# A change to a kernel

A Trainium2 kernel in raw Bass. Each change is traced through the code before it is run; then its result is given, and at the end why.

## The inputs

From the reference program:

~~~python
D_MODEL = 1024
BATCH = 1
SEQ = 1024
DEPTH = 1
DEC_BATCH = 1
DEC_SEQ = 2048
PAST_LEN = 128
D_MIX = D_MODEL
D_ATT = D_MIX // 2
D_POOL = D_MIX - D_ATT
N_HEADS = 8
QK_NOPE = 64
QK_ROPE = 32
V_DIM = D_ATT // N_HEADS
Q_LORA = 384
KV_LORA = 256
ROPE_THETA = 10000.0
Q_BLOCK = 128
POOL_WINDOWS = (2, 4, 8, 16)
N_POOL_GROUPS = len(POOL_WINDOWS)
POOL_GROUP = D_POOL // N_POOL_GROUPS
N_EXPERTS = 16
CAPACITY_FACTOR = 2
EXPERT_FF = 1024
D_IN = Q_LORA + KV_LORA + QK_ROPE + D_POOL
N_MOD = 6
EPS = 1e-6
kernel_name = "hymba_mla_pool_ec_moe_adaln_encoder"
_drawn_inputs = setup_inputs
def setup_inputs(seed: int = 0) -> dict:
    key = jax.random.key(seed)
    ks = jax.random.split(key, 20)
    f32 = jnp.float32
    L = DEPTH
    def nrm(k, shape, scale):
        return jax.random.normal(k, shape, f32) * scale
    mod_offset = jnp.array([0.0, 0.0, 1.0, 0.0, 0.0, 1.0], f32)[None, :, None]
    b_ada = (nrm(ks[5], (L, N_MOD, D_MODEL), 0.02) + mod_offset).reshape(L, N_MOD * D_MODEL)
    return {
        "x_prompt": nrm(ks[0], (BATCH, SEQ, D_MODEL), 1.0),
        "x_sample": nrm(ks[1], (DEC_BATCH, DEC_SEQ, D_MODEL), 1.0),
        "c_prompt": nrm(ks[2], (BATCH, D_MODEL), 1.0),
        "c_sample": nrm(ks[3], (DEC_BATCH, D_MODEL), 1.0),
        "w_ada": nrm(ks[4], (L, D_MODEL, N_MOD * D_MODEL), 0.1 * D_MODEL ** -0.5),
        "b_ada": b_ada,
        "w_in": nrm(ks[6], (L, D_MODEL, D_IN), D_MODEL ** -0.5),
        "q_norm_g": 1.0 + nrm(ks[7], (L, Q_LORA), 0.02),
        "kv_norm_g": 1.0 + nrm(ks[8], (L, KV_LORA), 0.02),
        "w_uq": nrm(ks[9], (L, Q_LORA, N_HEADS * (QK_NOPE + QK_ROPE)), Q_LORA ** -0.5),
        "w_ukv": nrm(ks[10], (L, KV_LORA, N_HEADS * (QK_NOPE + V_DIM)), KV_LORA ** -0.5),
        "w_pool": nrm(ks[11], (L, N_POOL_GROUPS, POOL_GROUP, POOL_GROUP), POOL_GROUP ** -0.5),
        "pool_scale": 1.0 + nrm(ks[12], (L, D_POOL), 0.1),
        "w_out": nrm(ks[13], (L, D_MIX, D_MODEL), D_MIX ** -0.5),
        "w_router": nrm(ks[14], (L, D_MODEL, N_EXPERTS), D_MODEL ** -0.5),
        "w_gate": nrm(ks[15], (L, N_EXPERTS, D_MODEL, EXPERT_FF), D_MODEL ** -0.5),
        "w_up": nrm(ks[16], (L, N_EXPERTS, D_MODEL, EXPERT_FF), D_MODEL ** -0.5),
        "w_down": nrm(ks[17], (L, N_EXPERTS, EXPERT_FF, D_MODEL), EXPERT_FF ** -0.5),
        "final_norm_g": 1.0 + nrm(ks[18], (D_MODEL,), 0.02),
    }
def setup_inputs(seed=0):
    import zlib
    import numpy as np
    out = dict(_drawn_inputs(seed))
    spreads = {}
    factors = {'q_norm_g': 8.0, 'kv_norm_g': 8.0, 'final_norm_g': 8.386, 'pool_scale': 5.114}
    for name, (base, spread) in spreads.items():
        noise = np.random.default_rng([zlib.crc32(name.encode()), seed]).standard_normal(out[name].shape)
        drawn = base * np.exp(spread * noise) if base else spread * noise
        out[name] = __import__('jax').numpy.asarray(drawn.astype(out[name].dtype))
    for name, factor in factors.items():
        out[name] = (out[name] * factor).astype(out[name].dtype)
    return out
~~~

## The kernel

This version passes the check below. Parts that the changes do not touch are left out, as marked.

~~~python
from contextlib import ExitStack
import numpy as np
import concourse.bass as bass
from concourse import mybir
F32 = mybir.dt.float32
F32R = mybir.dt.float32r
BF16 = mybir.dt.bfloat16
I32 = mybir.dt.int32
ALU = mybir.AluOpType
ACT = mybir.ActivationFunctionType
AX = mybir.AxisListType.X
P = 128
BANK = 512
D = 1024
KD = D // P
SEQS = (1024, 2048)
STARTS = (0, 1024)
TOKENS = sum(SEQS)
TILES = TOKENS // P
TILE0 = (0, SEQS[0] // P)
QL, KVL, ROPE, DP = 384, 256, 32, 512
D_IN = QL + KVL + ROPE + DP
HEADS, NOPE, VD = 8, 64, 64
QK = NOPE + ROPE
KQ, KKV = QL // P, KVL // P
KC = KQ + KKV
E = 16
FF = 1024
KF = FF // P
# ... lines 30 to 33 left out
QUADS, QUAD = 4, 32
def sequence(sem, start=0):
    count = [start]
# ... lines 37 to 41 left out
class Pools:
    before, used = [], []
    def __init__(self, nc, ctx, stage):
        self.nc, self.ctx, self.stage = nc, ctx, stage
        Pools.before, Pools.used = Pools.used, []
    def sb(self, name, shape, dt=F32):
        return self.ctx.enter_context(self.nc.sbuf_tensor(f"{self.stage}_{name}", shape, dt))
    def ps(self, name, shape=(P, BANK), dt=F32):
        return self.ctx.enter_context(self.nc.psum_tensor(f"{self.stage}_{name}", list(shape), dt))
    def sem(self, name):
        s = self.ctx.enter_context(self.nc.semaphore(f"{self.stage}_{name}"))
        Pools.used.append(s.num)
        return s
    def clear_last(self, pool):
        nums = sorted(Pools.before)
        while nums:
            n = 1
            while n < len(nums) and nums[n] == nums[0] + n:
# ... lines 60 to 154 stand in the diff
        junk = m.sb("junk", [P, 2, D])
        zjunk = m.sb("zjunk", [P, QL + KVL])
        hf = m.sb("hf", [P, 2, 2, T])
        hh = m.sb("hh", [P, 2, KD, T], F32R)
        hl = m.sb("hl", [P, 2, KD, T], F32R)
        rope = m.sb("rope", [P, TILES, 2, ROPE])
# ... lines 161 to 166 left out
        ct = m.sb("ct", [P, 2, 2, KC * P], F32R)
        krt = m.sb("krt", [ROPE, 2, 2, P], F32R)
        eps = m.sb("eps", [P, 1])
        t_ps = [m.ps(f"t_ps{i}") for i in range(2)]
# ... lines 171 to 177 stand in the diff
        rope_loaded = m.sem("rope_loaded")
        eps_set = m.sem("eps_set")
        x_squared = m.sem("x_squared")
# ... lines 181 to 186 left out
        h_lo_done = m.sem("h_lo_done")
# ... lines 188 to 195 left out
        u_stored = [m.sem(f"u_stored{i}") for i in range(2)]
        ct_ready = m.sem("ct_ready")
        ct_hi_done = m.sem("ct_hi_done")
# ... lines 199 to 206 stand in the diff
                g = group(b)
# ... lines 208 to 229 stand in the diff
                sp.wait_ge(ct_lo_done, n + 1)
                sp.dma_start(w["s_ct"][n].rearrange("p (l c) -> p l c", l=2),
# ... lines 232 to 237 stand in the diff
        @block.gpsimd
        def _(pool):
            m.clear_last(pool)
            for b in range(NB):
                pool.wait_ge(x_rstd, b + 1)
                for j in range(TB):
                    nc.gpsimd.tensor_scalar(x[:, b % 2, j, :], x[:, b % 2, j, :], ms[:, b, j:j + 1], None,
                                            ALU.mult).then_inc(x_normed, 1)
# ... lines 246 to 253 stand in the diff
                    if TB * b + j >= 2:
                        act.wait_ge(x_squared, TB * b + j - 1)
                    sq = nc.scalar.activation(junk[:, j % 2], x[:, b % 2, j, :], ACT.Square, scale=float(D) ** -0.5,
# ... lines 257 to 259 left out
                nc.scalar.activation(ms[:, b, :], ms[:, b, :], ACT.Sqrt, bias=eps[:, 0:1]).then_inc(x_std, 1)
            def modulate(b, c):
                i = KD // 2 * b + c
                act.wait_ge(xt_ready, i + 1)
                if i >= 2:
# ... lines 265 to 270 stand in the diff
                    nc.scalar.activation(hf[:, c % 2, a, :], t_ps[c % 2][:, a * T:(a + 1) * T], ACT.Identity,
                                         bias=keep["modc"][:, g, k:k + 1],
                                         scale=keep["modc"][:, g, KD + k:KD + k + 1]).then_inc(h_full, 1)
                act.wait_ge(h_full, 2 * (i + 1))
                nc.scalar.activation(hh[:, b % 2, 2 * c:2 * c + 2, :], hf[:, c % 2], ACT.Copy).then_inc(h_hi_done, 1)
            def latent_stats(n):
# ... lines 277 to 286 left out
                nc.scalar.activation(zms[:, n, :], zms[:, n, :], ACT.Sqrt, bias=eps[:, 0:1]).then_inc(z_std, 1)
            def latent_high(n):
                act.wait_ge(ct_ready, n + 1)
                if n >= 2:
                    act.wait_ge(ct_stored[n % 2], 32 * (n // 2))
# ... lines 292 to 307 stand in the diff
                        stats(b + 2)
                    if b + 1 < NB:
                        modulate(b + 1, 2 * j)
                    latent_stats(TB * b + j)
                    if b + 1 < NB:
                        modulate(b + 1, 2 * j + 1)
                    latent_high(TB * b + j)
# ... lines 315 to 320 stand in the diff
            def h_low(b, c):
                dve.wait_ge(h_hi_done, KD // 2 * b + c + 1)
                nc.vector.tensor_tensor(hl[:, b % 2, 2 * c:2 * c + 2, :], hf[:, c % 2],
                                        hh[:, b % 2, 2 * c:2 * c + 2, :].bitcast(F32),
# ... lines 325 to 341 stand in the diff
                    n = TB * b + j
                    if j == 1 and b + 2 < NB:
                        invert(b + 2)
                    if b + 1 < NB:
                        h_low(b + 1, 2 * j)
# ... lines 347 to 356 left out
                    nc.vector.tensor_tensor(kr[:, n, H:ROPE], tmp[:, 0, H:ROPE], tmp[:, 1, 0:H],
                                            ALU.add).then_inc(roped, 1)
# ... lines 359 to 363 left out
                    nc.vector.tensor_scalar(zr[:, n % 2, 0:QL], q_ps[:, 0:QL], zms[:, n, 0:1], None,
                                            ALU.mult).then_inc(z_normed, 1)
                    nc.vector.tensor_scalar(zr[:, n % 2, QL:QL + KVL], kv_ps[:, 0:KVL], zms[:, n, 1:2], None,
# ... lines 367 to 372 stand in the diff
                    nc.vector.tensor_copy(ut[:, n % 2].rearrange("p g t -> p (g t)"), u_ps[n % 2][:, :]
# ... lines 374 to 379 stand in the diff
                                            krt[:, n % 2, 0, :].bitcast(F32), ALU.subtract).then_inc(ct_lo_done, 1)
        @block.tensor
        def _(pe):
            def turn(b, c):
# ... lines 384 to 388 left out
                for a in range(2):
                    k = 2 * c + a
                    for j in range(TB):
                        mm = nc.tensor.transpose(t_ps[c % 2][:, (a * TB + j) * P:(a * TB + j + 1) * P],
                                                 x[:, b % 2, j, k * P:(k + 1) * P], keep["ident"][:, :])
                mm.then_inc(xt_ready, 1)
            def product(out, a_hi, a_lo, b_hi, b_lo, k):
# ... lines 396 to 403 stand in the diff
                    if n:
                        pe.wait_ge(z_normed, 2 * n)
# ... lines 406 to 424 stand in the diff
                        c0 = QL + KVL + ROPE + (j * UG + i) * P
                        for k in range(KD):
                            mm = product(u_ps[n % 2][:, i * T:(i + 1) * T], wh[:, k, c0:c0 + P], wl[:, k, c0:c0 + P],
                                         hh[:, b % 2, k, :], hl[:, b % 2, k, :], k)
                    mm.then_inc(u_ready, 1)
# ... lines 430 to 435 stand in the diff
                    pe.wait_ge(roped, 2 * (n + 1))
                    mm = nc.tensor.transpose(c_ps[1][0:ROPE, P:2 * P], kr[:, n, :], keep["ident"][:, :])
                    mm.then_inc(ct_ready, 1)
def latent_proj(nc, w, keep):
    TB = BANK // P
    NB = TILES // TB
# ... lines 442 to 444 left out
    BANKS = 8
    SLOTS = NQ + RT + KT + VT
# ... lines 447 to 455 left out
    PER = len(ORDER)
    SIMPLE = [i for i, (kind, _) in enumerate(ORDER) if kind in "kqv"]
    SLOT = {"q": 0, "r": NQ, "k": NQ + RT, "v": NQ + RT + KT}
    with ExitStack() as ctx:
# ... lines 460 to 468 left out
        ct = m.sb("ct", [P, 2, TB, 2, KC * P], F32R)
# ... lines 470 to 477 left out
        ps = [m.ps(f"ps{i}") for i in range(BANKS)]
# ... lines 479 to 481 left out
        tabs_in = m.sem("tabs_in")
        ct_in = [m.sem(f"ct_in{i}") for i in range(2)]
        w_hi_done = m.sem("w_hi_done")
        w_lo_done = m.sem("w_lo_done")
# ... lines 486 to 499 left out
        block = ctx.enter_context(nc.Block())
# ... lines 501 to 534 left out
        def _(pool):
# ... lines 536 to 538 left out
            def set_pads(n):
                first, last = ends_of(n)
# ... lines 541 to 547 left out
            for n, (g, c, o) in enumerate(JOBS):
# ... lines 549 to 552 left out
                for lev in range(1, c + 1):
                    r = 1 << (lev - 1)
                    lo, hi = 2 * r, SPAN + 2 * PAD - 2 * r + 1
                    src, dst = sums[:, (lev - 1) % 2], sums[:, lev % 2]
# ... lines 557 to 563 left out
                first, last = ends_of(n)
# ... lines 565 to 585 left out
        def _(sp):
            sp.dma_start(kvraw[:], w["w_ukv"][0].rearrange("(k p) n -> p k n", p=P)).then_inc(kv_in, 16)
            for name, k0, ks in (("q_norm_g", 0, KQ), ("kv_norm_g", KQ, KKV)):
                sp.dma_start(gain[:, k0:k0 + ks], w[name][0].rearrange("(k p) -> p k", p=P),
                             allow_slow_non_contiguous=True).then_inc(gain_in, 16)
            def load(b):
# ... lines 592 to 608 left out
            for i in range(P // ROPE):
                sp.dma_start(cos[i * ROPE:(i + 1) * ROPE, :], w["k_rope_t"][0:ROPE, :]).then_inc(tabs_in, 16)
                sp.dma_start(sin[i * ROPE:(i + 1) * ROPE, :], w["k_rope_t"][ROPE:, :]).then_inc(tabs_in, 16)
            sp.dma_start(edge[:].rearrange("p a b -> p (a b)"), w["k_edge"].partition_broadcast(P)).then_inc(edge_in, 16)
# ... lines 613 to 751 left out
def attention(nc, w, keep, g):
    S = SEQS[g]
    NT = S // P
# ... lines 755 to 759 left out
    PER = NG * NT
    RING = 4
# ... lines 762 to 815 left out
        block = ctx.enter_context(nc.Block())
# ... lines 817 to 901 left out
                    mm = nc.tensor.transpose(m_ps[MB - 1][0:1, c * P:(c + 1) * P], nmx[:, c:c + 1], keep["ident"][:, :])
# ... lines 903 to 1097 left out
        wraw = m.sb("wraw", [P, KD, D])
# ... lines 1099 to 1101 left out
        tabs_in = m.sem("tabs_in")
        w_in = [m.sem(f"w_in{i}") for i in range(KD)]
        w_scaled = m.sem("w_scaled")
        w_hi_done = m.sem("w_hi_done")
        w_lo_done = m.sem("w_lo_done")
        f_hi_done = m.sem("f_hi_done")
        f_lo_done = m.sem("f_lo_done")
        turned = m.sem("turned")
        turned_copied = m.sem("turned_copied")
        folded = m.sem("folded")
        block = ctx.enter_context(nc.Block())
        @block.sync
        def _(sp):
            sp.dma_start(wp[:], w["w_pool"][0].rearrange("g c d -> c g d")).then_inc(tabs_in, 16)
            sp.dma_start(scale[:, :], w["pool_scale"][0].rearrange("(g p) -> p g", p=P),
                         allow_slow_non_contiguous=True).then_inc(tabs_in, 16)
            for k in (*range(KA, KD), *range(KA)):
                sp.dma_start(wraw[:, k], w["w_out"][0][k * P:(k + 1) * P, :]).then_inc(w_in[k], 16)
        @block.gpsimd
        def _(pool):
            m.clear_last(pool)
            pool.wait_ge(tabs_in, 32)
            for g in range(KA):
                pool.wait_ge(w_in[KA + g], 16)
                if g >= 2:
                    pool.wait_ge(folded, g - 1)
                nc.gpsimd.tensor_scalar(scaled[:, g % 2], wraw[:, KA + g], scale[:, g:g + 1], None, ALU.mult).then_inc(w_scaled, 1)
# ... lines 1129 to 1132 left out
                mm = nc.tensor.transpose(t_ps[:, g * P:(g + 1) * P], wp[:, g, :], keep["ident"][:, :])
# ... lines 1134 to 1144 left out
        def _(act):
            def w_high(k):
                act.wait_ge(w_in[k], 16)
                nc.scalar.activation(keep["wo_h"][:, k, :], wraw[:, k, :], ACT.Copy).then_inc(w_hi_done, 1)
            act.wait_ge(turned, 1)
            nc.scalar.activation(wpt[:].rearrange("p g c -> p (g c)"), t_ps[:, :], ACT.Copy).then_inc(turned_copied, 1)
            for g in range(KA):
                act.wait_ge(folded, g + 1)
                nc.scalar.activation(keep["wo_h"][:, KA + g, :], y_ps[g % 2][:].rearrange("p c n -> p (c n)"),
                                     ACT.Copy).then_inc(f_hi_done, 1)
                w_high(g)
        @block.vector
        def _(dve):
            for g in range(KA):
                dve.wait_ge(f_hi_done, g + 1)
                nc.vector.tensor_tensor(keep["wo_l"][:, KA + g, :], y_ps[g % 2][:].rearrange("p c n -> p (c n)"),
                                        keep["wo_h"][:, KA + g, :].bitcast(F32), ALU.subtract).then_inc(f_lo_done, 1)
                dve.wait_ge(w_hi_done, g + 1)
                nc.vector.tensor_tensor(keep["wo_l"][:, g, :], wraw[:, g, :], keep["wo_h"][:, g, :].bitcast(F32),
                                        ALU.subtract).then_inc(w_lo_done, 1)
# ... lines 1165 to 1170 left out
        wh, wl = keep["wo_h"], keep["wo_l"]
# ... lines 1172 to 1189 left out
        tabs_in = m.sem("tabs_in")
# ... lines 1191 to 1210 left out
        block = ctx.enter_context(nc.Block())
# ... lines 1212 to 1318 left out
            def modulate(r, g):
                for u in range(2):
                    act.wait_ge(xn_done, 2 * r + u + 1)
                    act.dma_start(w["s_xn"][bass.ds(r * 2 * P + u * P, P), :], xn[:, u, :]).then_inc(xn_stored[u], 16)
                for k in range(KD):
                    act.wait_ge(xn_turned, KD // 2 * r + k // 2 + 1)
                    if k == 0 and (not isinstance(r, int) or r >= 1):
                        act.wait_ge(logits_ready, r)
                    nc.scalar.activation(h2[:, k, :], x_ps[:, k // 2 % 2, k % 2 * 2 * P:(k % 2 + 1) * 2 * P],
                                         ACT.Identity, bias=keep["modc"][:, g, 3 * KD + k:3 * KD + k + 1],
                                         scale=keep["modc"][:, g, 4 * KD + k:4 * KD + k + 1]).then_inc(h2_done, 1)
# ... lines 1330 to 1396 left out
    shape = [P, TILES, P // 2, 2]
# ... lines 1398 to 1408 left out
        mm = nc.tensor.matmul(out, keep["hot"][:, e % 2, t, :], val, start=(t in (0, NP)), stop=(t in (NP - 1, TILES - 1)))
# ... lines 1410 to 1415 left out
def selection(nc, w, keep):
    ROUNDS = 15
    WAYS = 4
    PIECES = 4
# ... lines 1420 to 1422 left out
    SLOTS = sum(CT)
# ... lines 1424 to 1433 left out
        first = m.sb("first", [P, E, TILES])
        ids = m.sb("ids", [P, TILES, 2], BF16)
        bit = m.sb("bit", [P, 2, WAYS, E], I32)
        quads = m.sb("quads", [P, E])
        thr = m.sb("thr", [P, 2, E])
        cand = m.sb("cand", [P, 2, WAYS, E])
        count = m.sb("count", [P, 2, E])
# ... lines 1441 to 1452 left out
        raw, wh, wl = (keep[name] for name in ("raw", "wh", "wl"))
        vals1, vals2, place, got, iota = (keep[name] for name in ("vals1", "vals2", "place", "got", "iota"))
        l_ps = m.ps("l_ps")
        c_ps = m.ps("c_ps")
        r_ps = m.ps("r_ps")
        g_ps = [m.ps(f"g_ps{i}") for i in range(2)]
        tabs_in = m.sem("tabs_in")
        quads_in = m.sem("quads_in")
        raw_in = [m.sem(f"raw_in{i}") for i in range(2)]
        w_hi_done = m.sem("w_hi_done")
        w_lo_done = m.sem("w_lo_done")
        turned = m.sem("turned")
# ... lines 1465 to 1472 left out
        block = ctx.enter_context(nc.Block())
        @block.gpsimd
        def _(pool):
            m.clear_last(pool)
            for i in range(PIECES):
                part = slice(i * KD // PIECES, (i + 1) * KD // PIECES)
                pool.wait_ge(w_hi_done, i + 1)
                nc.gpsimd.tensor_tensor(wl[:, 0, part, :], raw[:, 0, part, :], wh[:, 0, part, :].bitcast(F32),
                                        ALU.subtract).then_inc(w_lo_done, 1)
            pool.wait_ge(w_lo_done, PIECES)
# ... lines 1483 to 1583 left out
        def _(act):
            act.wait_ge(step_done, 3)
            nc.scalar.activation(aff[:], aff[:], ACT.Exp).then_inc(exp_done, 1)
            act.wait_ge(raw_in[0], 32)
            for i in range(PIECES):
                part = slice(i * KD // PIECES, (i + 1) * KD // PIECES)
                nc.scalar.activation(wh[:, 0, part, :], raw[:, 0, part, :], ACT.Copy).then_inc(w_hi_done, 1)
# ... lines 1591 to 1621 left out
def experts(nc, w, keep):
    CHUNKS = 6
    GU = 4
    PIECES = 4
    SLOTS = sum(CT)
    C = SLOTS * P
    NP = CT[0] * P
    KP = KD // PIECES
    TURNS = ((0, 1), (2,), (3,), (4,), (5, 6), (7,))
    with ExitStack() as ctx:
        m = Pools(nc, ctx, "moe")
        raw, wh, wl = (keep[name] for name in ("raw", "wh", "wl"))
        rows = m.sb("rows", [P, SLOTS, D])
# ... lines 1635 to 1637 left out
        silu = m.sb("silu", [P, 2, C])
        hf = m.sb("hf", [P, 2, C])
        hh = m.sb("hh", [P, KF, C], F32R)
        hl = m.sb("hl", [P, KF, C], F32R)
# ... lines 1642 to 1646 left out
        u_ps = [m.ps(f"u_ps{i}") for i in range(2)]
# ... lines 1648 to 1650 left out
        raw_in = [m.sem(f"raw_in{i}") for i in range(2)]
        w_hi_done = m.sem("w_hi_done")
        w_lo_done = m.sem("w_lo_done")
# ... lines 1654 to 1658 left out
        turned = m.sem("turned")
# ... lines 1660 to 1663 left out
        silu_done = m.sem("silu_done")
        h_full = m.sem("h_full")
        h_hi_done = m.sem("h_hi_done")
        h_lo_done = m.sem("h_lo_done")
# ... lines 1668 to 1674 left out
        block = ctx.enter_context(nc.Block())
# ... lines 1676 to 1750 left out
            def turn(e, k):
                if k == 0:
                    for s in range(SLOTS):
                        pe.wait_ge(gathered[s], (e + 1) * 16)
                if not (isinstance(e, int) and e == 0 and k < 2):
                    pe.wait_ge(x_full, (e * KD + k - 1) * 2)
                for s in range(SLOTS):
                    mm = nc.tensor.transpose(t_ps[k % 2][:, s * P:(s + 1) * P], rows[:, s, k * P:(k + 1) * P],
                                             keep["ident"][:, :])
                mm.then_inc(turned, 1)
# ... lines 1761 to 1814 left out
        def _(act):
            def split(e, c):
                s = c % 2
                if c >= 2 or not is_first(e):
                    act.wait_ge(raw_in[s], (e * (CHUNKS // 2) + c // 2) * 32)
                for i in range(PIECES):
                    part = slice(i * KP, (i + 1) * KP)
                    nc.scalar.activation(wh[:, s, part, :], raw[:, s, part, :], ACT.Copy).then_inc(w_hi_done, 1)
            def modulate(e, k):
                act.wait_ge(turned, e * KD + k + 1)
                if not (isinstance(e, int) and e == 0 and k < 2):
                    act.wait_ge(x_lo_done, e * KD + k - 1)
                for g, cols in enumerate((slice(0, NP), slice(NP, C))):
                    nc.scalar.activation(xf[:, k % 2, cols], t_ps[k % 2][:, cols], ACT.Identity,
                                         bias=keep["modc"][:, g, 3 * KD + k:3 * KD + k + 1],
                                         scale=keep["modc"][:, g, 4 * KD + k:4 * KD + k + 1]).then_inc(x_full, 1)
                if not is_first(e):
                    act.wait_ge(x_full, (e * KD + k + 1) * 2)
                    nc.scalar.activation(xh[:, k, :], xf[:, k % 2, :], ACT.Copy).then_inc(x_hi_done, 1)
            def body(e, last):
                for c in range(CHUNKS):
# ... lines 1836 to 1842 left out
                    if c < GU:
                        for i in range(2):
                            f = 2 * c + i
                            act.wait_ge(gu_ready, e * KF + f + 1)
                            nc.scalar.activation(silu[:, i, :], a_ps[i][:, 0:C], ACT.Silu).then_inc(silu_done, 1)
                            act.wait_ge(h_full, e * KF + f + 1)
                            nc.scalar.activation(hh[:, f, :], hf[:, i, :], ACT.Copy).then_inc(h_hi_done, 1)
# ... lines 1850 to 1857 left out
        def _(dve):
            def split(e, c):
                s = c % 2
                for i in range(PIECES):
                    part = slice(i * KP, (i + 1) * KP)
                    dve.wait_ge(w_hi_done, (e * CHUNKS + c - 1) * PIECES + i + 1)
                    nc.vector.tensor_tensor(wl[:, s, part, :], raw[:, s, part, :], wh[:, s, part, :].bitcast(F32),
                                            ALU.subtract).then_inc(w_lo_done, 1)
# ... lines 1866 to 1888 left out
            def body(e, last):
                for c in range(CHUNKS):
                    if c + 1 < CHUNKS or not last:
                        split(*((e, c + 1) if c + 1 < CHUNKS else (e + 1, 0)))
                    if c < GU:
                        for i in range(2):
                            f = 2 * c + i
                            dve.wait_ge(silu_done, e * KF + f + 1)
# ... lines 1897 to 1899 left out
                            nc.vector.tensor_tensor(hl[:, f, :], hf[:, i, :], hh[:, f, :].bitcast(F32),
                                                    ALU.subtract).then_inc(h_lo_done, 1)
# ... lines 1902 to 1921 left out
def final_norm(nc, w, keep):
    with ExitStack() as ctx:
# ... lines 1924 to 1939 left out
        block = ctx.enter_context(nc.Block())
        @block.gpsimd
        def _(pool):
            m.clear_last(pool)
        @block.sync
        def _(sp):
            sp.dma_start(gain[:, :], w["final_norm_g"].partition_broadcast(P)).then_inc(gain_in, 16)
            for b in range(BLOCKS):
                if b >= R:
                    sp.wait_ge(y_done, 2 * (b - R + 1))
                src = w["s_x"][b * 2 * P:(b + 1) * 2 * P, :].rearrange("(j p) d -> p j d", p=P)
                sp.dma_start(x[:, b % R], src).then_inc(x_in[b % R], 16)
        def store(act, b):
# ... lines 1953 to 1955 left out
            dst = w[("y_prompt", "y_sample")[g]][0][row:row + 2 * P, :].rearrange("(j p) d -> p j d", p=P)
            act.dma_start(dst, y[:, b % R]).then_inc(stored[b % R], 16)
        @block.scalar
        def _(act):
            act.wait_ge(eps_set, 1)
            for b in range(BLOCKS):
# ... lines 1962 to 1968 left out
                nc.scalar.activation(ms[:, 2 * b:2 * b + 2], ms[:, 2 * b:2 * b + 2], ACT.Sqrt,
                                     bias=eps[:, 0:1]).then_inc(std_done, 1)
# ... lines 1971 to 1976 left out
        def _(dve):
            nc.vector.memset(eps[:], EPS).then_inc(eps_set, 1)
            dve.wait_ge(gain_in, 16)
            for b in range(BLOCKS):
                dve.wait_ge(std_done, b + 1)
                nc.vector.reciprocal(ms[:, 2 * b:2 * b + 2], ms[:, 2 * b:2 * b + 2]).then_inc(rstd_done, 1)
                dve.wait_ge(rstd_done, b + 1)
                for j in range(2):
                    nc.vector.scalar_tensor_tensor(y[:, b % R, j, :], x[:, b % R, j, :], ms[:, 2 * b + j:2 * b + j + 1],
                                                   gain[:, :], ALU.mult, ALU.mult).then_inc(y_done, 1)
def build(nc, w):
    keep = {}
    def tile(ctx, name, shape, dt=F32, side=None):
        keep[name] = ctx.enter_context(nc.sbuf_tensor(f"keep_{name}", shape, dt, side=side))
    with ExitStack() as ctx:
        moe_ctx = ctx.enter_context(ExitStack())
        tile(ctx, "ident", [P, P])
# ... lines 1994 to 2000 stand in the diff
            attention(nc, w, keep, g)
        with ExitStack() as route_ctx:
            tile(route_ctx, "logits", [P, TOKENS])
            with ExitStack() as out_ctx:
                tile(out_ctx, "wo_h", [P, KD, D], F32R)
# ... lines 2006 to 2008 left out
            tile(moe_ctx, "raw", [P, 2, KD, BANK], side="right")
            tile(moe_ctx, "wh", [P, 2, KD, BANK], F32R, side="right")
            tile(moe_ctx, "wl", [P, 2, KD, BANK], F32R, side="right")
# ... lines 2012 to 2036 left out
def constants():
# ... lines 2038 to 2046 left out
    turned = rope[TILE0[1]:].reshape(SEQS[1], 2, ROPE).transpose(1, 2, 0).copy()
# ... lines 2048 to 2051 left out
    for size in WINDOWS:
        count = np.minimum(t + size // 2, SEQS[0]) - np.maximum(t - size // 2, 0)
# ... lines 2054 to 2062 left out
    first = np.ones((E, TILES), np.float32)
# ... lines 2064 to 2080 left out
    for name, shape in SCRATCH.items():
# ... lines 2082 to 2087 left out
~~~

## The check

Each version is built for the chip and then run in the instruction-level simulator with its race detector on. The run must end, and the outputs must be finite and agree with the reference within bounds. A version can fail by a data race, a semaphore race, a deadlock, NaN or inf, wrong values, a read of memory that it has not written, or a refusal by the build. The simulator fills memory that was never written with NaN and refuses most reads of bytes that still belong to an earlier tile.

## Change 1, to the kernel above

~~~diff
--- before.py
+++ after.py
@@ -60,95 +60,31 @@
                 n += 1
             pool.sem_clear(range(nums[0], nums[0] + n))
             nums = nums[n:]
-def modulation(nc, w, keep):
-    RING = 3
-    NCH = 6 * D // BANK
-    COLS = [part * KD + k for part in (0, 1, 3, 4) for k in range(KD)]
-    with ExitStack() as ctx:
-        m = Pools(nc, ctx, "ada")
-        ct = m.sb("ct", [P, 2, KD])
-        cs = m.sb("cs", [P, 2, KD])
-        wa = m.sb("wa", [P, RING, KD, BANK])
-        bias = m.sb("bias", [2, 6 * D])
-        rows = m.sb("rows", [2, 6 * D])
-        r_ps = [m.ps(f"r_ps{i}") for i in range(2)]
-        c_ps = [m.ps(f"c_ps{i}") for i in range(2)]
-        small_in = m.sem("small_in")
-        bias_in = m.sem("bias_in")
-        w_in = [m.sem(f"w_in{i}") for i in range(RING)]
-        silu_done = m.sem("silu_done")
-        chunk_done = m.sem("chunk_done")
-        rows_done = m.sem("rows_done")
-        turned = m.sem("turned")
-        cols_done = m.sem("cols_done")
-        gates_stored = m.sem("gates_stored")
-        block = ctx.enter_context(nc.Block())
-        w_ada = w["w_ada"][0].rearrange("(p k) n -> p k n", k=KD)
-        @block.sync
-        def _(sp):
-            for g, name in enumerate(("c_prompt", "c_sample")):
-                sp.dma_start(ct[:, g, :], w[name][0].rearrange("(p k) -> p k", k=KD)).then_inc(small_in, 16)
-            for n in range(NCH):
-                if n == 1:
-                    sp.dma_start(bias[:, :], w["b_ada"][0].partition_broadcast(2)).then_inc(bias_in, 16)
-                    sp.dma_start(keep["ident"][:, :], w["k_ident"]).then_inc(bias_in, 16)
-                if n >= RING:
-                    sp.wait_ge(chunk_done, n - RING + 1)
-                sp.dma_start(wa[:, n % RING], w_ada[:, :, n * BANK:(n + 1) * BANK]).then_inc(w_in[n % RING], 16)
-            sp.wait_ge(rows_done, NCH)
-            for a, part in enumerate((2, 5)):
-                for g in range(2):
-                    at = (2 * a + g) * D
-                    sp.dma_start(w["s_gates"][0:1, at:at + D],
-                                 rows[g:g + 1, part * D:(part + 1) * D]).then_inc(gates_stored, 16)
-            sp.wait_ge(gates_stored, 64)
-        @block.gpsimd
-        def _(pool):
-            m.clear_last(pool)
-        @block.scalar
-        def _(act):
-            act.wait_ge(small_in, 32)
-            nc.scalar.activation(cs[:], ct[:], ACT.Silu).then_inc(silu_done, 1)
-        @block.tensor
-        def _(pe):
-            pe.wait_ge(silu_done, 1)
-            for n in range(NCH):
-                pe.wait_ge(w_in[n % RING], 16 * (n // RING + 1))
-                if n >= 2:
-                    pe.wait_ge(rows_done, n - 1)
-                for k in range(KD):
-                    mm = nc.tensor.matmul(r_ps[n % 2][0:2, :], cs[:, :, k], wa[:, n % RING, k, :],
-                                          start=(k == 0), stop=(k == KD - 1))
-                mm.then_inc(chunk_done, 1)
-            pe.wait_ge(bias_in, 32)
-            pe.wait_ge(rows_done, NCH)
-            for i, j in enumerate(COLS):
-                half = i // (2 * KD)
-                c = 2 * (i % (2 * KD))
-                mm = nc.tensor.transpose(c_ps[half][:, c:c + 2], rows[:, j * P:(j + 1) * P], keep["ident"][0:2, 0:2])
-                mm.then_inc(turned, 1)
-        @block.vector
-        def _(dve):
-            dve.wait_ge(bias_in, 32)
-            for n in range(NCH):
-                dve.wait_ge(chunk_done, n + 1)
-                part = slice(n * BANK, (n + 1) * BANK)
-                nc.vector.tensor_tensor(rows[:, part], r_ps[n % 2][0:2, :], bias[:, part], ALU.add).then_inc(rows_done, 1)
-            for half, first in enumerate((0, 3 * KD)):
-                dve.wait_ge(turned, 2 * KD * (half + 1))
-                for g in range(2):
-                    cols = c_ps[half][:, 0:4 * KD].rearrange("p (k g) -> p g k", g=2)[:, g, :]
-                    nc.vector.tensor_copy(keep["modc"][:, g, first:first + KD], cols[:, 0:KD]).then_inc(cols_done, 1)
-                    nc.vector.tensor_scalar(keep["modc"][:, g, first + KD:first + 2 * KD], cols[:, KD:2 * KD], 1.0,
-                                            None, ALU.add).then_inc(cols_done, 1)
 def in_proj(nc, w, keep):
     TB = 2
     UG = DP // P // TB
     NB = TILES // TB
     T = TB * P
+    RING = 5
+    HALF = BANK // 2
+    EARLY = [(part, c) for c in range(D // BANK) for part in range(2)]
+    LATE = [(part, c) for part in range(2, 6) for c in range(D // HALF)]
+    PAIRS = KD // 2
+    LOADS = [("a", i) for i in range(2 * PAIRS)]
+    for i in range(PAIRS):
+        LOADS += [("w", i), ("a", 2 * PAIRS + 2 * i), ("a", 2 * PAIRS + 2 * i + 1)]
+    LOADS += [("w", k) for k in range(PAIRS, KD)]
+    LOADS += [("a", len(EARLY) * PAIRS + i) for i in range(2 * len(LATE))]
+    SPOT = {load: i for i, load in enumerate(LOADS)}
     with ExitStack() as ctx:
         m = Pools(nc, ctx, "inp")
-        wraw = m.sb("wraw", [P, 2, D_IN])
+        raw = m.sb("raw", [P, RING, D_IN])
+        cond = m.sb("cond", [P, 2, KD])
+        silu = m.sb("silu", [P, 2, KD])
+        quads = m.sb("quads", [P, E])
+        bias = m.sb("bias", [6 * KD, P])
+        biasc = m.sb("biasc", [P, 6 * KD])
+        rows = m.sb("rows", [P, 2, BANK])
         wh = m.sb("wh", [P, KD, D_IN], F32R)
         wl = m.sb("wl", [P, KD, D_IN], F32R)
         x = m.sb("x", [P, 2, TB, D])
@@ -171,7 +107,18 @@
         q_ps, kv_ps = m.ps("q_ps"), m.ps("kv_ps")
         u_ps = [m.ps(f"u_ps{i}") for i in range(2)]
         c_ps = [m.ps(f"c_ps{i}") for i in range(2)]
-        w_loaded = [m.sem(f"w_loaded{k}") for k in range(2)]
+        raw_in = [m.sem(f"raw_in{i}") for i in range(RING)]
+        cond_in = m.sem("cond_in")
+        tabs_in = m.sem("tabs_in")
+        silu_done = m.sem("silu_done")
+        partials_cleared = m.sem("partials_cleared")
+        bias_turned = m.sem("bias_turned")
+        bias_done = m.sem("bias_done")
+        piece_done = m.sem("piece_done")
+        rows_done = m.sem("rows_done")
+        mod_turned = m.sem("mod_turned")
+        mod_done = m.sem("mod_done")
+        gates_stored = m.sem("gates_stored")
         w_hi_done = m.sem("w_hi_done")
         w_lo_done = m.sem("w_lo_done")
         x_loaded = [m.sem(f"x_loaded{i}") for i in range(2)]
@@ -199,8 +146,14 @@
         ct_lo_done = m.sem("ct_lo_done")
         ct_stored = [m.sem(f"ct_stored{i}") for i in range(2)]
         block = ctx.enter_context(nc.Block())
+        w_ada = w["w_ada"][0].rearrange("(p k) n -> p k n", k=KD)
         def group(b):
             return 0 if b * TB < TILE0[1] else 1
+        def raw_spot(kind, i):
+            at = SPOT[kind, i]
+            return raw[:, at % RING], raw_in[at % RING], 16 * (at // RING + 1)
+        def late_of(n):
+            return n - 1 if 1 <= n <= len(LATE) else None
         @block.sync
         def _(sp):
             def load(b):
@@ -208,22 +161,46 @@
                 row = b * T - STARTS[g]
                 src = w[("x_prompt", "x_sample")[g]][0][row:row + T, :]
                 sp.dma_start(x[:, b % 2], src.rearrange("(j p) d -> p j d", p=P)).then_inc(x_loaded[b % 2], 16)
-            def load_w(k):
-                sp.dma_start(wraw[:, k % 2, :], w["w_in"][0][k * P:(k + 1) * P, :]).then_inc(w_loaded[k % 2], 16)
+            def load_raw(kind, i):
+                at = SPOT[kind, i]
+                if at >= RING:
+                    was, j = LOADS[at - RING]
+                    if was == "w":
+                        sp.wait_ge(w_lo_done, j + 1)
+                    else:
+                        sp.wait_ge(piece_done, j + 1)
+                dst = raw[:, at % RING]
+                if kind == "w":
+                    src = w["w_in"][0][i * P:(i + 1) * P, :]
+                elif i < len(EARLY) * PAIRS:
+                    part, c = EARLY[i // PAIRS]
+                    k = 2 * (i % PAIRS)
+                    dst = dst[:, 0:2 * BANK].rearrange("p (k n) -> p k n", k=2)
+                    src = w_ada[:, k:k + 2, part * D + c * BANK:part * D + (c + 1) * BANK]
+                else:
+                    part, c = LATE[(i - len(EARLY) * PAIRS) // 2]
+                    k = KD // 2 * (i % 2)
+                    dst = dst[:, 0:KD // 2 * HALF].rearrange("p (k n) -> p k n", k=KD // 2)
+                    src = w_ada[:, k:k + KD // 2, part * D + c * HALF:part * D + (c + 1) * HALF]
+                sp.dma_start(dst, src).then_inc(raw_in[at % RING], 16)
+            for g, name in enumerate(("c_prompt", "c_sample")):
+                sp.dma_start(cond[:, g, :], w[name][0].rearrange("(p k) -> p k", k=KD)).then_inc(cond_in, 16)
             load(0)
-            for k in range(2):
-                load_w(k)
+            sp.dma_start(keep["ident"][:, :], w["k_ident"]).then_inc(tabs_in, 16)
+            sp.dma_start(bias[:, :], w["b_ada"][0].rearrange("(j p) -> j p", p=P)).then_inc(tabs_in, 16)
+            sp.dma_start(quads[:, :], w["k_quads"]).then_inc(tabs_in, 16)
+            for kind, i in LOADS[:len(EARLY) * PAIRS + KD]:
+                load_raw(kind, i)
             load(1)
             sp.dma_start(rope[:], w["k_rope"].rearrange("t p a c -> p t a c")).then_inc(rope_loaded, 16)
-            for k in range(KD):
-                if k >= 2:
-                    sp.wait_ge(w_lo_done, k - 1)
-                    load_w(k)
             for n in range(TILES):
                 b = n // TB
                 if n % TB == 0 and b + 2 < NB:
                     sp.wait_ge(xt_ready, KD // 2 * (b + 1))
                     load(b + 2)
+                if late_of(n + 1) is not None:
+                    for i in range(2):
+                        load_raw("a", len(EARLY) * PAIRS + 2 * late_of(n + 1) + i)
                 sp.wait_ge(u_copied, n + 1)
                 sp.dma_start(w["s_ut"][n % TB * UG:(n % TB + 1) * UG, :, b * T:(b + 1) * T].rearrange("g p t -> p g t"),
                              ut[:, n % 2]).then_inc(u_stored[n % 2], 16)
@@ -232,6 +209,15 @@
                              ct[:, n % 2].bitcast(F32)).then_inc(ct_stored[n % 2], 16)
                 sp.dma_start(w["s_kr"][:, :, n * P:(n + 1) * P].rearrange("l r t -> r l t"),
                              krt[:, n % 2].bitcast(F32)).then_inc(ct_stored[n % 2], 16)
+                if n == len(LATE) + 1:
+                    sp.wait_ge(mod_done, len(EARLY) + len(LATE))
+                    for a, part in enumerate((2, 5)):
+                        for g in range(2):
+                            at = (2 * a + g) * D
+                            sp.dma_start(w["s_gates"][0, at:at + D].rearrange("(k p) -> p k", p=P),
+                                         keep["modc"][:, g, part * KD:(part + 1) * KD],
+                                         allow_slow_non_contiguous=True).then_inc(gates_stored, 16)
+            sp.wait_ge(gates_stored, 64)
             for i in range(2):
                 sp.wait_ge(u_stored[i], 16 * TILES // 2)
                 sp.wait_ge(ct_stored[i], 32 * TILES // 2)
@@ -246,8 +232,9 @@
         @block.scalar
         def _(act):
             def w_high(k):
-                act.wait_ge(w_loaded[k % 2], 16 * (k // 2 + 1))
-                nc.scalar.activation(wh[:, k, :], wraw[:, k % 2, :], ACT.Copy).then_inc(w_hi_done, 1)
+                spot, sem, count = raw_spot("w", k)
+                act.wait_ge(sem, count)
+                nc.scalar.activation(wh[:, k, :], spot, ACT.Copy).then_inc(w_hi_done, 1)
             def stats(b):
                 act.wait_ge(x_loaded[b % 2], 16 * (b // 2 + 1))
                 for j in range(TB):
@@ -265,6 +252,8 @@
                     act.wait_ge(h_lo_done, i - 1)
                 if c == 0 and b >= 2:
                     act.wait_ge(u_ready, TB * (b - 1))
+                if b == 0 and c % 2 == 0:
+                    act.wait_ge(mod_done, c + 2)
                 g = group(b)
                 for a in range(2):
                     k = 2 * c + a
@@ -292,16 +281,19 @@
                 nc.scalar.activation(ct[:, n % 2, 0, 0:BANK], c_ps[0][:, :], ACT.Copy).then_inc(ct_hi_done, 1)
                 nc.scalar.activation(ct[:, n % 2, 0, BANK:], c_ps[1][:, 0:P], ACT.Copy).then_inc(ct_hi_done, 1)
                 nc.scalar.activation(krt[:, n % 2, 0, :], c_ps[1][0:ROPE, P:2 * P], ACT.Copy).then_inc(ct_hi_done, 1)
+            act.wait_ge(cond_in, 32)
+            nc.scalar.activation(silu[:], cond[:], ACT.Silu).then_inc(silu_done, 1)
             act.wait_ge(eps_set, 1)
             stats(0)
-            for k in range(2):
+            for half in range(2):
+                if half:
+                    for k in range(PAIRS):
+                        w_high(k)
+                for c in (2 * half, 2 * half + 1):
+                    modulate(0, c)
+            for k in range(PAIRS, KD):
                 w_high(k)
             stats(1)
-            for c in range(KD // 2):
-                modulate(0, c)
-                w_high(2 + c)
-            for k in range(2 + KD // 2, KD):
-                w_high(k)
             for b in range(NB):
                 for j in range(TB):
                     if j == 1 and b + 2 < NB:
@@ -315,6 +307,24 @@
         @block.vector
         def _(dve):
             nc.vector.memset(eps[:], EPS).then_inc(eps_set, 1)
+            for ps in (u_ps[0], u_ps[1], c_ps[1]):
+                nc.vector.memset(ps[:, :], 0.0).then_inc(partials_cleared, 1)
+            def copy_rows(i, ps):
+                dve.wait_ge(piece_done, PAIRS * (i + 1) if i < len(EARLY) else
+                            PAIRS * len(EARLY) + 2 * (i - len(EARLY) + 1))
+                if i >= 2:
+                    dve.wait_ge(mod_turned, i - 1)
+                nc.vector.tensor_copy(rows[:, i % 2, 0:ps.shape[-1]], ps).then_inc(rows_done, 1)
+            def add_bias(i, ps, part, first, count):
+                j = part * KD + first
+                nc.vector.tensor_tensor(keep["modc"][:, :, j:j + count], ps.rearrange("p (k g) -> p g k", g=2),
+                                        biasc[:, j:j + count].unsqueeze(1).broadcast_to([P, 2, count]),
+                                        ALU.add).then_inc(mod_done, 1)
+            def early(i):
+                part, c = EARLY[i]
+                count = BANK // P
+                dve.wait_ge(mod_turned, i + 1)
+                add_bias(i, c_ps[i % 2][:, 0:2 * count], part, c * count, count)
             def invert(b):
                 dve.wait_ge(x_std, b + 1)
                 nc.vector.reciprocal(ms[:, b, :], ms[:, b, :]).then_inc(x_rstd, 1)
@@ -325,17 +335,32 @@
                                         ALU.subtract).then_inc(h_lo_done, 1)
             def w_low(k):
                 dve.wait_ge(w_hi_done, k + 1)
-                nc.vector.tensor_tensor(wl[:, k, :], wraw[:, k % 2, :], wh[:, k, :].bitcast(F32),
+                nc.vector.tensor_tensor(wl[:, k, :], raw_spot("w", k)[0], wh[:, k, :].bitcast(F32),
                                         ALU.subtract).then_inc(w_lo_done, 1)
+            dve.wait_ge(bias_turned, 1)
+            by_part = q_ps[:, 0:6 * KD].rearrange("p (h a k) -> p h a k", h=2, a=3)
+            to_part = biasc[:, :].rearrange("p (h a k) -> p h a k", h=2, a=3)
+            nc.vector.tensor_copy(to_part[:, :, 0:3:2, :], by_part[:, :, 0:3:2, :]).then_inc(bias_done, 1)
+            nc.vector.tensor_scalar(to_part[:, :, 1:2, :], by_part[:, :, 1:2, :], 1.0, None, ALU.add).then_inc(bias_done, 1)
             invert(0)
-            for k in range(2):
+            for i in range(2):
+                copy_rows(i, u_ps[i][:, :])
+            dve.wait_ge(bias_done, 2)
+            for i in range(2):
+                early(i)
+            for c in range(2):
+                h_low(0, c)
+            for i in range(2):
+                for k in (2 * i, 2 * i + 1):
+                    w_low(k)
+                copy_rows(2 + i, u_ps[i][:, :])
+            for i in range(2):
+                early(2 + i)
+            for c in range(2, KD // 2):
+                h_low(0, c)
+            for k in range(PAIRS, KD):
                 w_low(k)
             invert(1)
-            for c in range(KD // 2):
-                h_low(0, c)
-                w_low(2 + c)
-            for k in range(2 + KD // 2, KD):
-                w_low(k)
             dve.wait_ge(rope_loaded, 16)
             for b in range(NB):
                 for j in range(TB):
@@ -367,6 +392,9 @@
                                             ALU.mult).then_inc(z_normed, 1)
                     if b + 1 < NB:
                         h_low(b + 1, 2 * j + 1)
+                    d = late_of(n)
+                    if d is not None:
+                        copy_rows(len(EARLY) + d, c_ps[1][:, HALF:])
                     dve.wait_ge(u_ready, n + 1)
                     if n >= 2:
                         dve.wait_ge(u_stored[n % 2], 16 * (n // 2))
@@ -374,6 +402,10 @@
                                           ).then_inc(u_copied, 1)
                     dve.wait_ge(ct_hi_done, 3 * (n + 1))
                     hi, lo = (ct[:, n % 2, i, :] for i in range(2))
+                    if d is not None:
+                        part, c = LATE[d]
+                        count = HALF // P
+                        add_bias(len(EARLY) + d, c_ps[1][:, HALF:HALF + 2 * count], part, c * count, count)
                     nc.vector.tensor_tensor(lo[:, 0:BANK], c_ps[0][:, :], hi[:, 0:BANK].bitcast(F32), ALU.subtract)
                     nc.vector.tensor_tensor(lo[:, BANK:], c_ps[1][:, 0:P], hi[:, BANK:].bitcast(F32), ALU.subtract)
                     nc.vector.tensor_tensor(krt[:, n % 2, 1, :], c_ps[1][0:ROPE, P:2 * P],
@@ -396,8 +428,44 @@
                 nc.tensor.matmul(out, a_hi, b_hi, start=(k == 0), stop=False)
                 nc.tensor.matmul(out, a_hi, b_lo, start=False, stop=False)
                 return nc.tensor.matmul(out, a_lo, b_hi, start=False, stop=(k == KD - 1))
-            for c in range(KD // 2):
-                turn(0, c)
+            def partial(i, ps, k, raw_k):
+                q = k % QUADS * QUAD
+                return nc.tensor.matmul(ps[q:q + 2, :], silu[:, :, k], raw_k, start=(k < QUADS), stop=(k >= KD - QUADS))
+            def early(i):
+                for a in range(PAIRS):
+                    spot, sem, count = raw_spot("a", i * PAIRS + a)
+                    pe.wait_ge(sem, count)
+                    if a == 0 and i >= 2:
+                        pe.wait_ge(rows_done, i - 1)
+                    for k in range(2):
+                        mm = partial(i, u_ps[i % 2], 2 * a + k, spot[:, k * BANK:(k + 1) * BANK])
+                    mm.then_inc(piece_done, 1)
+            def late(d):
+                for a in range(2):
+                    spot, sem, count = raw_spot("a", len(EARLY) * PAIRS + 2 * d + a)
+                    pe.wait_ge(sem, count)
+                    for k in range(KD // 2):
+                        mm = partial(d, c_ps[1][:, HALF:], KD // 2 * a + k, spot[:, k * HALF:(k + 1) * HALF])
+                    mm.then_inc(piece_done, 1)
+            def join(i, ps, count):
+                pe.wait_ge(rows_done, i + 1)
+                for c in range(count):
+                    mm = nc.tensor.matmul(ps[:, 2 * c:2 * c + 2], rows[:, i % 2, c * P:(c + 1) * P], quads[:, 0:2],
+                                          start=True, stop=True)
+                mm.then_inc(mod_turned, 1)
+            pe.wait_ge(tabs_in, 48)
+            nc.tensor.transpose(q_ps[:, 0:6 * KD], bias[:, :], keep["ident"][0:6 * KD, 0:6 * KD]).then_inc(bias_turned, 1)
+            pe.wait_ge(silu_done, 1)
+            pe.wait_ge(partials_cleared, 3)
+            for half in range(2):
+                for i in (2 * half, 2 * half + 1):
+                    early(i)
+                for i in (2 * half, 2 * half + 1):
+                    if half:
+                        pe.wait_ge(mod_done, i - 1)
+                    join(i, c_ps[i % 2], BANK // P)
+                for c in (2 * half, 2 * half + 1):
+                    turn(0, c)
             for b in range(NB):
                 for j in range(TB):
                     n = TB * b + j
@@ -406,19 +474,27 @@
                         pe.wait_ge(roped, 2 * n)
                         pe.wait_ge(z_squared, 2 * n)
                     token = slice(j * P, (j + 1) * P)
-                    if b + 1 < NB:
+                    if b + 1 < NB and n:
                         turn(b + 1, 2 * j)
-                    for ps, c0, size in ((q_ps, 0, QL), (kv_ps, QL, KVL + ROPE)):
-                        for k in range(KD):
-                            if j == 0 and c0 == 0 and k % 2 == 0:
-                                pe.wait_ge(h_lo_done, KD // 2 * b + k // 2 + 1)
-                            if n == 0 and c0 == 0:
-                                pe.wait_ge(w_lo_done, k + 1)
-                            mm = product(ps[:, 0:size], hh[:, b % 2, k, token], hl[:, b % 2, k, token],
-                                         wh[:, k, c0:c0 + size], wl[:, k, c0:c0 + size], k)
+                    parts = ((q_ps, 0, QL), (kv_ps, QL, KVL + ROPE))
+                    for part, k in (((p, k) for k in range(KD) for p in parts) if n == 0 else
+                                    ((p, k) for p in parts for k in range(KD))):
+                        ps, c0, size = part
+                        if j == 0 and c0 == 0 and k % 2 == 0:
+                            pe.wait_ge(h_lo_done, KD // 2 * b + k // 2 + 1)
+                        if n == 0 and c0 == 0:
+                            pe.wait_ge(w_lo_done, k + 1)
+                        mm = product(ps[:, 0:size], hh[:, b % 2, k, token], hl[:, b % 2, k, token],
+                                     wh[:, k, c0:c0 + size], wl[:, k, c0:c0 + size], k)
                     mm.then_inc(z_ready, 1)
+                    if n == 0:
+                        turn(1, 0)
                     if b + 1 < NB:
                         turn(b + 1, 2 * j + 1)
+                    d = late_of(n)
+                    if d is not None:
+                        pe.wait_ge(ct_lo_done, n)
+                        late(d)
                     if n >= 2:
                         pe.wait_ge(u_copied, n - 1)
                     for i in range(UG):
@@ -430,6 +506,8 @@
                     pe.wait_ge(z_normed, 2 * (n + 1))
                     if n:
                         pe.wait_ge(ct_lo_done, n)
+                    if d is not None:
+                        join(len(EARLY) + d, c_ps[1][:, HALF:], HALF // P)
                     for c in range(KC):
                         mm = nc.tensor.transpose(c_ps[c // 4][:, c % 4 * P:(c % 4 + 1) * P],
                                                  zr[:, n % 2, c * P:(c + 1) * P], keep["ident"][:, :])
@@ -1994,7 +2072,6 @@
         tile(ctx, "modc", [P, 2, 6 * KD])
         tile(ctx, "index", [P, E, sum(CT)], I32)
         tile(ctx, "gate", [P, E, sum(CT)])
-        modulation(nc, w, keep)
         in_proj(nc, w, keep)
         latent_proj(nc, w, keep)
         for g in (1, 0):
~~~

### Trace

1. The hunks in order.
- The `modulation` stage goes, with its `ada` buffers, semaphores and block.
- `in_proj` gains `RING`, `EARLY`, `LATE`, `LOADS`, `SPOT`, a 5-slot `raw` in place of `wraw`, and `cond`, `silu`, `quads`, `bias`, `biasc`, `rows`.
- Semaphores: `raw_in[5]`, `cond_in`, `tabs_in`, `piece_done`, `rows_done`, `mod_turned`, `mod_done`, `gates_stored` and others.
- Sync: ring loads, table loads, late loads per tile, gate stores at n = 17.
- Scalar: Silu, `modulate(0, c)` waits on `mod_done`, a new prologue order.
- Vector: PSUM memsets, bias copies, `copy_rows`, `add_bias`.
- Tensor: partial products in `u_ps` and `c_ps[1]`, `join`, interleaved q/kv at n = 0, `turn(1, 0)` moved.
- `build` drops the `modulation` call.

2. Space. `raw` is 5·1184·4 = 23680 bytes, `rows` 4096, `bias` 512, and the small ones about 400. The old `wraw` was 9472, so growth is near 19 KB. `wh` and `wl` take 75776, `x` 16384, `junk` 8192, `hh` and `hl` 32768, `hf` 4096, `ct` 10240, `rope` 6144, `krt` 2048, `zjunk` 2560. With omitted `ut`, `zr`, `kr` estimated from their uses at 4096, 5120 and 3072, the sum is near 201 KB against about 213 KB usable. The omitted shapes keep this an estimate, with roughly 11 KB to spare. PSUM stays at eight banks.

3. Do names the removed stage supplied still have writers? `keep["ident"]` is loaded under `tabs_in`, and the tensor queue waits `tabs_in, 48` for exactly three DMAs before its first transpose. `modc` comes from `add_bias`; `s_gates` from the new stores. `clear_last` finds an empty `Pools.before`, so its `while nums` ends at once.

4. Load order. `LOADS` is a0..a7 at 0..7; w0, a8, a9, w1, a10, a11, w2, a12, a13, w3, a14, a15 at 8..19; w4..w7 at 20..23; a16 onward from 24. The first slice, 16 + 8 = 24, ends after w7. Each load waits for its slot's last user: `piece_done, j + 1` or `w_lo_done, j + 1`. Pieces are counted in index order, and so are w_low calls. One load per slot is in flight, so `16 * (at // RING + 1)` is unambiguous.

5. Can the prologue lock up? Positions 0..12 need only a0..a7 consumed. Tensor runs early(0), early(1); Vector does copy_rows(0), (1), then early(0), (1), giving `mod_done` 2. Scalar's `modulate(0, 0)` needs 2. Position 13 (a11) needs w0 lowered: w_high(0) follows modulate(0, 1), and w_low(0) precedes copy_rows(2), which needs 12 pieces. Position 19 (a15) needs w2: w_low(2) precedes copy_rows(3). Position 16 needs w1, lowered before copy_rows(2). Position 22 needs w3, lowered before copy_rows(3). Tensor's early(3) needs `rows_done` 2, already met. join(2) needs `rows_done` 3, join(3) needs 4. Then early(2), (3) on Vector bring `mod_done` to 4, which modulate(0, 2) awaits. No cycle closes.

6. After that, w_low(4..7), stats(1), invert(1). `load(1)` follows position 23, whose wait is a14. At n = 0 `turn(1, 0)` now follows the products, and Scalar reaches modulate(1, 0) only in its n = 0 trip, while the products need only `h_lo_done` 4 and `w_lo_done` 8. Both are met. The order of turns stays (1,0), (1,1).

7. Are the n = 0 products right? q comes before kv for each k, so the waits under `c0 == 0` cover both. The groups are in separate banks, and the last `mm` is kv at k = 7, later than every q product; the Trainium skill's TensorE page says matmuls complete in program order. The old bias reading of `q_ps` precedes w_low(0) on Vector, so `w_lo_done, 1` orders the overwrite.

8. Partial sums. Rows q, q+1 with q = 0, 32, 64, 96 are started for k = 0..3 and added to for k = 4..7. The PSUM page puts the zero region at bank × quadrant, so the start at quadrant 32 leaves quadrant 0's bits. Early pieces carry k = 2a, 2a+1; late ones k = 4a..4a+3; both fit 1024 of 1184 columns. The silu and weight layouts both use `(p k)`.

9. What of partitions no partial writes? Three memsets of `u_ps[0]`, `u_ps[1]`, `c_ps[1]` precede, closed by `partials_cleared, 3`. Later, join leaves finite values in columns 256..259 of `c_ps[1]` on all partitions, and the next copy reads them. They matter only where `quads[p, 0:2]` is nonzero. The build of `k_quads` is left out; its name and `QUAD = 32` suggest one at p % 32 == e, in which case every weighted row is freshly written. That point rests on an unseen line.

10. Late trips. n = 1: Sync issued positions 24, 25 at n = 0 (waiting a15, w4). Tensor waits `ct_lo_done, 1`, writes `c_ps[1][:, 256:512]`, and `piece_done` becomes 18. copy_rows(4) awaits 16 + 2 = 18 and `mod_turned` 3, out of 4. join(4) waits `rows_done, 5`. Transposes use columns 0..255 of that bank. n = 8: positions 38, 39, loaded at n = 7, wait pieces 26 and 27 (late(4), (5) at n = 5, 6). n = 16: d = 15, `mod_done` 20.

11. Bank conflicts in `c_ps[1]`: late(d) follows `ct_lo_done, n`, incremented after Vector's add_bias and subtracts of n-1, themselves after all three Scalar reads. copy_rows reads while Tensor writes `u_ps`. join waits for that copy. add_bias comes after `ct_hi_done, 3 * (n + 1)`, which follows `ct_ready`, so after join and after Scalar's reads. In the prologue, early(2) waits `rows_done` 1 before `u_ps[0]`, and join(2) waits `mod_done` 1 before `c_ps[0]`. The n = 0 transposes follow w_low(7), later than Vector's early(3).

12. `rows` reuse: copy_rows(i) waits `mod_turned, i - 1`, so join(i-2) is done. `biasc` is read after `bias_done, 2`, a real wait on the same engine. The bias plus 1 hits a = 1 in both halves, parts 1 and 4, as the removed code did. EARLY covers columns c·4..c·4+3 of parts 0 and 1, which modulate(0, 2c..2c+1) reads.

13. Gates: at n = 17 Sync waits 20, the total of 4 + 16. `(k p) -> p k` puts modc's column k, partition p at element k·128 + p, the old order. Four stores make 64, waited before the stage ends. Each add_bias has one PSUM and one SBUF input; memsets and outputs in PSUM are fp32. All are legal.

14. Weighing: no fault was found in the printed lines. The riskiest new access is the late partial into `c_ps[1]`, a bank all three engines share, and `pe.wait_ge(ct_lo_done, n)` before `late(d)` closes it, with `rows_done` closing join. Residual doubt lies in `k_quads`, the SBUF total and the view helpers on `biasc`. The forecast is a pass.

Verdict before the run: it passes the check (chance of passing: 84 in 100).

### Result

The version passed the check. It also gave the right result on a Trainium2 chip.

## Why change 1 passed

A near version failed with a data race:

~~~text
PsumBankConflict: PSUM bank conflict (core 0): PE WRITE(inp_c_ps1) and the earlier DVE READ(inp_c_ps1) both use PSUM bank 7, partitions 0-31, and nothing orders them: the earlier instruction is DVE instruction #52 and engine PE is only synchronized with DVE instructions through #50.
Prior Instruction I-1115 : DVE TensorCopy wait:S[inp_mod_turned]>=3 out=[dt.float32@inp_rows_set:[[1024, 128], [1, 256]]] in=[dt.float32@inp_c_ps1_set+256:[[512, 128], [1, 256]]]  update:S[inp_rows_done]++1
[cut]
~~~

From that version to this one:

~~~diff
--- before.py
+++ after.py
@@ -507,9 +507,9 @@
                     if n:
                         pe.wait_ge(ct_lo_done, n)
+                    if d is not None:
+                        join(len(EARLY) + d, c_ps[1][:, HALF:], HALF // P)
                     for c in range(KC):
                         mm = nc.tensor.transpose(c_ps[c // 4][:, c % 4 * P:(c % 4 + 1) * P],
                                                  zr[:, n % 2, c * P:(c + 1) * P], keep["ident"][:, :])
-                    if d is not None:
-                        join(len(EARLY) + d, c_ps[1][:, HALF:], HALF // P)
                     pe.wait_ge(roped, 2 * (n + 1))
                     mm = nc.tensor.transpose(c_ps[1][0:ROPE, P:2 * P], kr[:, n, :], keep["ident"][:, :])
~~~

The easiest place to break is bank sharing in `c_ps[1]`. At n = 1, Vector's `copy_rows(len(EARLY) + d, c_ps[1][:, HALF:])` reads columns 256 to 511, while Tensor's transpose for c = 4 writes `c_ps[1][:, 0:128]` (from `c // 4`). The columns are disjoint but the bank and partitions are the same. The PSUM page says such a pair collides whatever the address, and the message applies the same rule.

In this version `join(len(EARLY) + d, ...)` stands before the transpose loop. Its first line, `pe.wait_ge(rows_done, i + 1)`, holds the in-order Tensor queue until the copy has completed, so `join` also guards the transposes behind it.

The near version puts `join` after the loop. The latest Vector work that Tensor has then waited for is `z_normed, 2 * (n + 1)`; `ct_lo_done, n` belongs to the tile before. Vector issues `h_low(b + 1, 2 * j + 1)` next and the copy after that, which fits the message: synchronized through #50, the reader being #52. The printed wait `S[inp_mod_turned]>=3` identifies `copy_rows(4)`, the trip n = 1. The message cuts off the writer's text, but the code leaves one candidate at n = 1: the c = 4 transpose is the only `c_ps[1]` write between the `z_normed` wait and `join`'s wait on the copy, and the copy itself waits for the writes of `late(0)`.

Of the other `c_ps[1]` accesses, `late(d)` is held by `ct_lo_done, n`, and `add_bias` by `ct_hi_done, 3 * (n + 1)`.

The trace in hindsight. The forecast was right. Steps 10 and 11 decided it. The recounted positions (13 waits w0, 23 waits a14, 38 and 39 wait pieces 26 and 27), `piece_done` 18 at n = 1 and `mod_done` 20 agree with the code.

There is one gap. Step 10 separates the transposes by columns 0..255, and step 11 says only that "join waits for that copy". Neither says that `join` must come before the c = 4 transpose, which is the order that the near version breaks.

Step 2 used estimates for omitted buffers, and step 9 a guess at `k_quads`. The passing build settles that the buffers fit, and the correct outputs in the simulator and on the chip support the guess about the table.

To carry over. When a new Vector read shares a PSUM bank and a 32-partition quadrant with later Tensor writes, even in other columns, check that the Tensor wait for that read comes before the first such write, not only before the instruction that consumes the copied data.
